# A change to a kernel

A Trainium2 kernel in raw Bass. Each change is traced through the code before it is run; then its result is given, and at the end why.

## The inputs

From the reference program:

~~~python
D_MODEL = 1024
BATCH = 1
SEQ = 256
DEPTH = 2
HEAD_DIM = 64
MIX_WIDTH = D_MODEL
GROUP_WIDTH = MIX_WIDTH // 2
N_HEADS = GROUP_WIDTH // HEAD_DIM
CONV_WIDTH = 31
MOBA_BLOCK = 256
MOBA_TOPK = 3
MOBA_Q_CHUNK = 32
NSA_KV_HEADS = 2
NSA_KV_WIDTH = NSA_KV_HEADS * HEAD_DIM
NSA_CMP_LEN = 32
NSA_CMP_STRIDE = 16
NSA_CMP_HIDDEN = 256
NSA_SEL_BLOCK = 64
NSA_TOPN = 16
NSA_WINDOW = 512
NSA_Q_CHUNK = 64
NSA_FORCE = 1e4
SWA_KV_HEADS = 2
SWA_KV_WIDTH = SWA_KV_HEADS * HEAD_DIM
SWA_WINDOW = 128
BAND_Q_BLOCK = 128
EPS = 1e-6
NEG = -1e30
TINY = 1e-30
EVEN_SIZES = (GROUP_WIDTH, GROUP_WIDTH, GROUP_WIDTH, GROUP_WIDTH, GROUP_WIDTH, GROUP_WIDTH, GROUP_WIDTH)
ODD_SIZES = (GROUP_WIDTH, NSA_KV_WIDTH, NSA_KV_WIDTH, NSA_KV_WIDTH, NSA_KV_WIDTH, NSA_KV_WIDTH,
             NSA_KV_WIDTH, 3 * N_HEADS, GROUP_WIDTH, GROUP_WIDTH, SWA_KV_WIDTH, SWA_KV_WIDTH, GROUP_WIDTH)
EVEN_IN = sum(EVEN_SIZES)
ODD_IN = sum(ODD_SIZES)
DEPTH_2 = 1
RET_HEADS = 4
RET_DK = 256
def setup_inputs(seed=0):
    out = dict(first_inputs(seed))
    for name, value in second_inputs(seed + 1).items():
        if name != "x":
            out[name + "_2"] = value
    return out
def setup_inputs(seed=0):
    import zlib
    import numpy as np
    out = dict(_drawn_inputs(seed))
    spreads = {}
    factors = {'norm_g': 4.363,
     'a_conv_b': 3.586,
     'a_ln_g': 8.0,
     'a_ln_b': 8.0,
     'b_qnorm_g': 8.0,
     'b_knorm_g': 8.0,
     'c_qnorm_g': 8.0,
     'c_knorm_cmp_g': 8.0,
     'c_knorm_slc_g': 8.0,
     'c_knorm_win_g': 8.0,
     'c_pos_k': 8.0,
     'c_pos_v': 35.793,
     'c_k_b1': 8.0,
     'c_k_b2': 37.169,
     'c_v_b1': 35.309,
     'c_v_b2': 22.521,
     'd_qnorm_g': 8.0,
     'd_knorm_g': 8.0,
     'd_sinks': 41.216,
     'norm1_g_2': 5.464,
     'ret_gn_g_2': 37.312,
     'ret_gn_b_2': 36.731,
     'norm2_g_2': 17.156,
     'norm_f_g_2': 24.008,
     'rel_bias_2': 27.355}
    for name, (base, spread) in spreads.items():
        noise = np.random.default_rng([zlib.crc32(name.encode()), seed]).standard_normal(out[name].shape)
        drawn = base * np.exp(spread * noise) if base else spread * noise
        out[name] = jnp.asarray(drawn.astype(out[name].dtype))
    for name, factor in factors.items():
        out[name] = (out[name] * factor).astype(out[name].dtype)
    return out
~~~

## The kernel

This version passes the check below. Parts that the changes do not touch are left out, as marked.

~~~python
import numpy as np
import concourse.bass as bass
from concourse import mybir
from contextlib import ExitStack
F32 = mybir.dt.float32
F32R = mybir.dt.float32r
ALU = mybir.AluOpType
ACT = mybir.ActivationFunctionType
AX = mybir.AxisListType
P = 128
S = 256
TT = S // P
D = 1024
KD = D // P
GW = 512
HD = 64
# ... lines 17 to 29 left out
ADA = 6 * D // P
# ... lines 31 to 34 left out
HALF_LINE = 8
EARLY_AT, LATE_AT = 4096 + HALF_LINE, 16384 + HALF_LINE
EV = dict(uv=0, ug=512, za=1024, bq=1536, bk=2048, bv=2560, zb=3072)
# ... lines 38 to 44 left out
BEFORE_NORM = dict(x2=("ak2_0", "ak2_1"), x3=("f1_0", "f1_1"))
XW, XSTEP = S + 2, S + 16
# ... lines 47 to 66 left out
    own = lambda names: [(n, [n]) for n in names]
# ... lines 68 to 92 left out
GROUPS = [g for g, _ in PLAN]
GROUP_AT = {n: i for i, n in enumerate(GROUPS)}
UNITS_OF = dict(PLAN)
WEIGHTS = list(dict.fromkeys(u for _, us in PLAN for u in us))
WEIGHT_AT = {n: i for i, n in enumerate(WEIGHTS)}
# ... lines 98 to 101 left out
def take_banks():
    bank, uses, last, count = {}, {}, {}, {}
    for n, g in enumerate(BANKED):
        b = min(range(2 if g in TWO else NPP), key=lambda x: last.get(x, -1))
        bank[g], uses[g] = b, count.get(b, 0)
# ... lines 107 to 112 left out
SPLIT = [u for u in WEIGHTS if u in SPLIT_SOON or WEIGHT_AT[u] >= WEIGHT_AT["ak2_0"] and u[:2] != "ad"]
SPLIT_AT = {n: i for i, n in enumerate(SPLIT)}
def unit_shape(u):
    if u in OD_ONE:
        return 8, sum(n for _, n in OD_ONE[u])
# ... lines 118 to 120 left out
def take_slots(units, slots_of):
    at, before, last = [], [], {}
# ... lines 123 to 137 left out
RAW_AT, RAW_BEFORE = take_slots(WEIGHTS, raw_slots_of)
# ... lines 139 to 148 left out
def loads_after():
    out, most = {}, -1
    for u in LOADS:
        before = RAW_BEFORE[WEIGHT_AT[u]]
# ... lines 153 to 201 left out
UNITS = attention_units()
# ... lines 203 to 206 left out
PART = {p: [u for u in range(len(UNITS)) if UNITS[u][0] == p] for p in "bcda"}
STEPS_TO = {p: UNITS[PART[p][-1]][1] + 1 for p in "bcda"}
NORMS = ["x0", "bq0", "bq1", "bk0", "bk1", "x1", "kskw", "qc0", "qc1", "qd0", "cmp", "qd1", "kd", "x2", "x3", "xf"]
NORM_AT = {n: i for i, n in enumerate(NORMS)}
# ... lines 211 to 216 left out
def mixer_kernel(nc, a, out):
    ctx = ExitStack()
    with ctx:
        sems = {}
        def sem(name):
            if name not in sems:
                sems[name] = ctx.enter_context(nc.semaphore(name))
            return sems[name]
        def sb(name, shape, dt=F32):
            return ctx.enter_context(nc.sbuf_tensor(name, shape, dt))
# ... lines 227 to 230 left out
        def fl(ap):
            return ap.rearrange("p k t -> p (k t)")
# ... lines 233 to 235 left out
        xT = sb("xT", [P, KD, S])
# ... lines 237 to 239 left out
        wide = sb("wide", [P, KD * S])
        cols = sb("cols", [P, N_COLS])
        small = sb("small", [P, sum(SMALL.values())])
        mod = sb("mod", [P, ADA])
        gain1 = sb("gain1", [P, KD])
        gain2 = sb("gain2", [P, KD])
# ... lines 246 to 256 left out
        bn = sb("bn", [P, 2, 10])
# ... lines 258 to 314 left out
        x_gain = dict(x2=over("x_gain_two", prob2, HALF_LINE, [P, 2, KD, XSTEP]),
                      x3=over("x_gain_three", arena, 12032 + HALF_LINE, [P, 2, KD, XSTEP]))
# ... lines 317 to 344 left out
        st = ctx.enter_context(nc.psum_tensor("sums", [P, 512], F32))
        sc = [ctx.enter_context(nc.psum_tensor(f"scores{i}", [P, 512], F32)) for i in range(2)]
# ... lines 347 to 353 left out
        proj_ready = sem("proj_ready")
# ... lines 355 to 358 left out
        stream_sq = sem("stream_sq")
        norm_sq, norm_sum = sem("norm_sq"), sem("norm_sum")
        norm_var, norm_sqrt, norm_done = sem("norm_var"), sem("norm_sqrt"), sem("norm_done")
# ... lines 362 to 364 left out
        pv_ready, po_free = sem("pv_ready"), sem("po_free")
# ... lines 366 to 371 left out
        def bank(name):
            return pp[BANK_OF[name]]
# ... lines 374 to 377 left out
        def gain_parts_of(name, k):
            return (KD + 1) * list(BEFORE_NORM).index(name) + k + 2
        def evacuated(name):
            return bank_free[BANK_OF[name]], USES[name] + 1
        def free_of(name):
            return bank_free[BANK_OF[name]]
# ... lines 384 to 399 left out
        class Steps:
# ... lines 401 to 405 left out
            def settle(self):
                self.eng.wait_ge(self.sem, self.n)
        block = ctx.enter_context(nc.Block())
        @block.sync
        def _(sp):
# ... lines 411 to 414 left out
            for u in LOADS[1:]:
                n = WEIGHT_AT[u]
                before = RAW_BEFORE[n]
# ... lines 418 to 469 left out
        def _(pool):
# ... lines 471 to 489 left out
        def _(pe):
# ... lines 491 to 633 left out
            def column_sums(k, first, stop):
                for t in range(TT):
                    at = S * k + P * t
                    last = nc.tensor.matmul(st[:, 2 * t:2 * t + 2], wide[:, at:at + P], ones[:, 0:2], start=first and t == 0,
                                            stop=stop and t == TT - 1)
                return last
# ... lines 640 to 704 left out
            def transposes(u, r):
# ... lines 706 to 708 left out
                before = rounds_before(u) + r - (part != "a")
# ... lines 710 to 772 left out
            def chunk(name, j, half=None, src=None):
# ... lines 774 to 776 left out
                src = h_one if src is None and name not in SPLIT_AT else src
# ... lines 778 to 790 left out
            def attention(units, fill, begun=0):
                for u in units[begun:2]:
                    scores(u)
                for i, u in enumerate(units):
                    if i + 2 < len(units):
                        scores(units[i + 2])
                    before, after = around(fill[i])
# ... lines 798 to 850 left out
            column_sums(0, True, True).then_inc(norm_sum, 1)
# ... lines 852 to 882 left out
            def output(stream, product, fill):
# ... lines 884 to 889 left out
                stream_sums(stream, 3)
                ada(fill[1], lambda: stream_spread(stream))
            def gained_products(name, i, ks):
                u, parts_at = BEFORE_NORM[name][i], x_gain[name]
                whi, wlo = weight(u)
                for k in ks:
                    if i == 0:
                        pe.wait_ge(sem("gain_parts"), gain_parts_of(name, k))
                    for j in range(2):
                        dst, c = pair_bank(i, j)[:, 0:XW], slice(P * j, P * j + P)
                        hi, lo = parts_at[:, 0, k, 0:XW], parts_at[:, 1, k, 0:XW]
                        nc.tensor.matmul(dst, whi[:, k, c], hi, start=k == 0, stop=False)
                        second_half(u, k)
                        nc.tensor.matmul(dst, wlo[:, k, c], hi, start=False, stop=False)
                        last = nc.tensor.matmul(dst, whi[:, k, c], lo, start=False, stop=k == KD - 1)
                if ks[-1] == KD - 1:
                    last.then_inc(proj_ready, 1)
            def around_norm(name, part):
                n = NORM_AT[name]
                assert n == state["norm"]
                pe.wait_ge(sc_free, PART[part][-1] + 1)
                pe.wait_ge(pt_ready, rounds_before(PART[part][-1] + 1))
                pe.wait_ge(po_free, STEPS_TO[part])
# ... lines 913 to 920 stand in the diff
                gained_products(name, 1, range(KD))
            y_of = lambda k: pe.wait_ge(po_free, STEPS_TO["b"] + 2 * (k // 2) + 2) if k % 2 == 0 else None
            def convolved_product(i):
                if i == 0:
                    two_units(("wo0_0", "wo0_1"), convolved(1, 4), state["pair"])
                elif i > 1:
                    project(f"wo0_{i}")
            output("x1", convolved_product, ("ad2", "ad3"))
            project_two(("kcvc", "kskw"), 1)
            split_tokens("vsvw", 2 * P)
            head_sums("kskw")
            project("qc0")
            spread("sp_ks", 0, 1, "kskw")
            spread("sp_kw", 1, 1, "kskw")
# ... lines 935 to 1065 left out
            def merged_product(i):
                if i == 0:
                    ready = lambda k: pe.wait_ge(y_ready, 12 + k // 2 + 1)
# ... lines 1069 to 1085 left out
        def _(act):
            state = dict(hi=0)
            def passing(name, most=len(SPLIT)):
                while state["hi"] < min(len(SPLIT), most):
                    m = state["hi"]
                    v = SPLIT[m]
                    n = WEIGHT_AT[v]
                    old = GROUP_AT["wr0"] - 1 if v in HI_MORE else -1 if HI_BEFORE[m] is None else LAST_READ[SPLIT[HI_BEFORE[m]]]
                    loaded = LOADED_AFTER[v] + (v != "kskw") if v in SPLIT_SOON else max(LOADED_AFTER[v], GROUP_AT["wo1_0"] - 1)
                    if max(old, loaded) >= GROUP_AT[name]:
                        break
                    kt, w = unit_shape(v)
                    if HI_BEFORE[m] is not None:
                        act.wait_ge(proj_ready, LAST_READ[SPLIT[HI_BEFORE[m]]] + 1)
                    elif v in HI_MORE:
                        act.wait_ge(po_free, STEPS_TO["a"])
                    act.wait_ge(raw_in[RAW_AT[n]], raw_target(n))
                    nc.scalar.activation(hi_slots[HI_AT[m]][:, 0:kt * w], raw_slots[RAW_AT[n]][:, 0:kt * w], ACT.Copy) \
                        .then_inc(hi_ready, 1)
                    state["hi"] += 1
            def ready(name, ahead=True):
                if ahead:
                    passing(name)
                act.wait_ge(proj_ready, GROUP_AT[name] + 1)
                return bank(name)
# ... lines 1111 to 1126 left out
            def root(name):
                if name in COLUMNS:
                    act.wait_ge(norm_var, NORM_AT[name] + 1)
                    nc.scalar.activation(rstd_of(name), rstd_of(name), ACT.Sqrt).then_inc(norm_sqrt, 1)
                    return
                if name in STREAM:
                    act.wait_ge(norm_sum, NORM_AT[name] + 1)
                    act.wait_ge(norm_done, NORM_AT[name])
                    nc.scalar.activation(stream_rstd, st[:, 0:4], ACT.Sqrt, bias=eps, scale=1.0 / D).then_inc(norm_sqrt, 1)
                    return
                v = rstd[:, 0:NORM_W.get(name, 512)]
                act.wait_ge(norm_var, NORM_AT[name] + 1)
                nc.scalar.activation(v, v, ACT.Sqrt).then_inc(norm_sqrt, 1)
# ... lines 1140 to 1169 left out
            def transposed_out(u, rounds):
                part, step, br, last_br, at, qt, n = UNITS[u]
                m = 3 if part == "a" else 4
                for r in rounds:
# ... lines 1174 to 1180 left out
                    nc.scalar.activation(pT(u, br, r)[0:w, 0:m, :], cut(transposed(u, r)[0:w, 0:P * m], P), ACT.Copy).then_inc(pt_ready, 1)
            two = lambda t, i: fl(t[:, 2 * i:2 * i + 2])
            hi_of = lambda i: fl(parts[:, 0, 2 * i:2 * i + 2])
            def between(name):
                if name[0] == "z":
# ... lines 1186 to 1188 left out
                    nc.scalar.activation(dst, ready(name)[:], ACT.Tanh, scale=0.5).then_inc(sem("z_tanh"), 1)
                elif name == "L:centre":
                    act.wait_ge(sem("ln_centred"), 1)
                    nc.scalar.activation(wide[:, 1024:2048], fl(yT0[:, 0:4]), ACT.Square).then_inc(sem("ln_sq"), 1)
# ... lines 1193 to 1195 left out
                elif name == "L:scale":
# ... lines 1197 to 1199 left out
                    for c in range(4):
                        if c == 3:
                            convolved_high(Y_ORDER[1])
                        nc.scalar.activation(wide[:, 1024 + S * c:1024 + S * c + S], yT0[:, c, :], ACT.Silu, bias=col("a_ln_b", c),
                                             scale=col("a_ln_g", c)).then_inc(sem("ln_silu"), 1)
# ... lines 1205 to 1215 left out
            def attention(units, fill, begun=0):
                for u in units[begun:1]:
                    exps(u)
                for i, u in enumerate(units):
                    before, after = around(fill[i])
# ... lines 1221 to 1247 left out
            def operand_high(pieces):
                for i, (dst, src, wait) in enumerate(pieces):
                    for w in wait:
                        act.wait_ge(*w)
                    nc.scalar.activation(dst, src, ACT.Copy).then_inc(y_hi, 1)
# ... lines 1253 to 1265 left out
            copy_out("uv1", wide[:, 512:1024])
            copy_out("ug1", tmp[:, 1], fn=ACT.Sigmoid)
            for k in range(KD):
                nc.scalar.activation(parts[:, 0, k, :], h_zero[:, k, :], ACT.Copy).then_inc(sem("h0_high"), 1)
            table(ACT.Sqrt)
            head_squares("bq0", fl(bqT[:, 0:2]))
            head_squares("bq1", fl(bqT[:, 2:4]))
            root("bq0")
            head_squares("bk0", fl(bkT[:, 0:2]))
            root("bq1")
            head_squares("bk1", fl(bkT[:, 2:4]))
            root("bk0")
            root("bk1")
            copy_tokens("bv0", bv[:, :, 0:256])
            copy_tokens("bv1", bv[:, :, 256:512])
            table(ACT.Exp)
            narrow_attention(PART["b"], FILL_B)
# ... lines 1283 to 1302 stand in the diff
            copy_out("kcvc", fl(kcv))
            act.wait_ge(*evacuated("kcvc"))
            for f in range(2):
                for g in range(2):
                    act.dma_start(pairs[HD * f:HD * f + HD, :, g, 0:S - f], kcv[HD * g:HD * g + HD, :, f:S]) \
                        .then_inc(sem("pairs_in"), 16)
            head_squares("kskw", arena[:, L + 2048:L + 2560])
            values = cut(ready("vsvw")[:], S)
            nc.scalar.activation(vs, values[:, :, 0:P], ACT.Copy).then_inc(sem("vs_ready"), 1)
            nc.scalar.activation(vw, values[:, :, P:2 * P], ACT.Copy).then_inc(free_of("vsvw"), 1)
            root("kskw")
            head_squares("qc0", fl(qcT[:, 0:2]))
            head_squares("qc1", fl(qcT[:, 2:4]))
            root("qc0")
            b = cut(ready("vdgt")[:], S)
            nc.scalar.activation(vd, b[:, :, 0:P], ACT.Copy).then_inc(sem("vd_ready"), 1)
            root("qc1")
            nc.scalar.activation(gates, b[:, :, P:P + 24], ACT.Sigmoid).then_inc(free_of("vdgt"), 1)
            def hidden_silu(v, group, bias):
                b = ready(group, False)
                for k in range(2):
                    last = nc.scalar.activation(hid_x[:, v, k, :], b[:, 32 * k:32 * k + 30], ACT.Silu, bias=col(bias, k))
                last.then_inc(free_of(group), 1)
            def hidden_copy(v, group):
                b = ready(group, v == 0)
                nc.scalar.activation(hid_row[:, v, :], b[:, 0:2 * P], ACT.Copy).then_inc(free_of(group), 1)
            hidden_copy(0, "hidk")
            head_squares("qd0", fl(qdT[:, 0:2]))
            hidden_silu(0, "hTk", "c_k_b1")
            hidden_copy(1, "hidv")
            b = ready("kc2", False)
            nc.scalar.activation(kcn, b[:, 0:30], ACT.Identity, bias=col("c_k_b2")).then_inc(free_of("kc2"), 1)
            act.wait_ge(*evacuated("kc2"))
            act.wait_ge(norm_sum, NORM_AT["cmp"])
            nc.scalar.activation(sq[:, 0:30], kcn, ACT.Square).then_inc(norm_sq, 1)
            hidden_silu(1, "hTv", "c_v_b1")
            head_squares("qd1", fl(qdT[:, 2:4]))
            table(ACT.Sqrt)
            root("qd0")
            root("cmp")
            head_squares("kd", kdT)
            root("qd1")
            root("kd")
# ... lines 1346 to 1352 stand in the diff
                if name == "rq0":
                    for i in range(2):
                        for j in range(2):
                            act.wait_ge(sem("pair_scaled"), 2 * i + j + 1)
                            k_out = akT[:, 2, 512 * i + S * j:512 * i + S * j + S]
                            nc.scalar.activation(k_out, k_out, ACT.Identity, bias=pair_shift(i, j)).then_inc(sem("pair_shifted"), 1)
            for i in range(RH):
                passing(f"rv{i}")
                for t in range(TT):
                    copy_out(f"rv{i}:{t}", rv[:, t, RDV * i:RDV * i + RDV])
            def dilated_out(names):
                for name in names:
                    g, i = int(name[2]), int(name[-1])
                    if name[1] == "v":
                        passing(name)
                        for t in range(TT):
                            copy_out(f"{name}:{t}", av[:, g, t, :])
                    else:
                        copy_out(name, (aqT if name[1] == "q" else akT)[:, g, 512 * i:512 * i + 512],
                                 scale=P ** -0.5 if name[1] == "q" else 1.0)
            act.wait_ge(sem("ada_used"), len(ADA_VECTOR))
            for h in range(RH):
                dilated_out(RET_FILL[2 * h])
                passing(RET_FILL[2 * h + 1][0])
                for t in range(TT):
                    act.wait_ge(sem("ret_var"), 2 * h + t + 1)
                    nc.scalar.activation(bn[:, t, 8:9], bn[:, t, 8:9], ACT.Sqrt).then_inc(sem("ret_sqrt"), 1)
                dilated_out(RET_FILL[2 * h + 1])
                for half in range(2):
                    b = ready(f"rt{h}_{half}")
                    for j in range(2):
                        c = 4 * h + 2 * half + j
                        last = nc.scalar.activation(yretT[:, c, :], b[:, S * j:S * j + S], ACT.Identity,
                                                    bias=col("ret_gn_b_2", c), scale=col("ret_gn_g_2", c))
                    last.then_inc(free_of(f"rt{h}_{half}"), 1)
            passing("av2")
            exps(PART["a"][0])
            dilated_out(RET_FILL[8])
            attention(PART["a"], FILL_A, 1)
            merged_high = lambda pieces: operand_high([(hi_of(i), two(mT, i), [(sem("merged"), i + 1)]) for i in pieces])
            for name in BRANCHES:
                if name == BRANCHES[-1]:
                    merged_high(range(3))
# ... lines 1396 to 1402 stand in the diff
            for i in range(16):
                if i < 2:
                    passing(f"f1_{i}")
                    for j in range(2):
                        act.wait_ge(sem("pair_scaled"), 4 + 2 * i + j + 1)
# ... lines 1408 to 1414 left out
                nc.scalar.activation(two(hid_hi, i), tmp[:, i % 2], ACT.Square).then_inc(sem("hid_high"), 1)
            for i in range(8):
                passing(f"f2_{i}")
                stream_squares(i, i + 1, f"f2_{i}")
                if i < KD - 1:
                    gained(i)
            root("xf")
            gained(KD - 1)
            for i in range(4):
                act.wait_ge(h_full, KD * 3 + i + 1)
                act.dma_start(out[:, 512 * i:512 * i + 512], wide[:, 512 * i:512 * i + 512]).then_inc(sem("stored"), 16)
            act.wait_ge(sem("stored"), 64)
        @block.vector
        def _(dve):
            own = Steps(dve, "dve_step")
            V = nc.vector
            def ready(name):
                dve.wait_ge(proj_ready, GROUP_AT[name] + 1)
                return bank(name)
            def variance(name):
                n = NORM_AT[name]
                w = NORM_W.get(name, 512)
                dve.wait_ge(norm_sum, n + 1)
                if name in K_NORMS:
                    V.tensor_scalar(rstd_of(name), st[:, 0:8], 1.0 / HD, EPS, ALU.mult, ALU.add).then_inc(norm_var, 1)
                    return
                if n:
                    dve.wait_ge(norm_done, n)
                if name in Q_NORMS:
                    V.tensor_scalar(rstd_of(name), st[:, 0:8], HD * EPS, None, ALU.add).then_inc(norm_var, 1)
                    return
                V.tensor_scalar(rstd[:, 0:w], st[:, 0:w], 1.0 / HD, EPS, ALU.mult, ALU.add).then_inc(norm_var, 1)
            def inverse(name, w):
                dve.wait_ge(norm_sqrt, NORM_AT[name] + 1)
                own.did(V.reciprocal(rstd[:, 0:w], rstd[:, 0:w]))
                own.settle()
            def stream_norm(name, gain, shift=None, pair=None):
                n = STREAM[name]
                full = lambda k: h_one[:, k, :] if n == 1 else wide[:, S * k:S * k + S]
                def low(k):
                    dve.wait_ge(h_hi, KD * (n - 1) + k + 1)
                    h, hi = full(k), parts[:, 0, k, :].bitcast(F32)
                    if shift is None:
                        V.tensor_tensor(parts[:, 1, k, :], h, hi, ALU.subtract).then_inc(h_ready, 1)
# ... lines 1459 to 1461 left out
                dve.wait_ge(norm_sqrt, NORM_AT[name] + 1)
# ... lines 1463 to 1465 left out
                if name == "xf":
                    for i in range(4):
                        dve.wait_ge(sem("x_gained"), 2 * i + 2)
                        V.tensor_tensor(cut(wide[:, 512 * i:512 * i + 512], S), h32[:, 2 * i:2 * i + 2],
                                        spread.unsqueeze(1).broadcast_to([P, 2, S]), ALU.mult).then_inc(h_full, 1)
                    return
                for k in range(KD):
                    V.scalar_tensor_tensor(full(k), xT[:, k, :], gain[:, k:k + 1], spread, ALU.mult, ALU.mult).then_inc(h_full, 1)
# ... lines 1474 to 1480 left out
                V.tensor_copy(bn[:, 0, 9:10], stream_rstd[:, 0:1]).then_inc(norm_done, 1)
            def head_norm_end(name, src, dst, gain):
                if name in COLUMNS:
                    dve.wait_ge(norm_sqrt, NORM_AT[name] + 1)
                    if name in Q_NORMS:
                        dve.wait_ge(*evacuated(src))
                    V.reciprocal(rstd_of(name), rstd_of(name)).then_inc(norm_done, 1)
# ... lines 1488 to 1490 left out
                dve.wait_ge(*evacuated(src))
                V.scalar_tensor_tensor(dst, dst, col(gain), rstd[:, 0:w], ALU.mult, ALU.mult).then_inc(norm_done, 1)
            def keys_out(group, src, dst, gain):
                dve.wait_ge(*evacuated(src))
                b = ready(group)
                V.scalar_tensor_tensor(dst, b[:, 0:dst.shape[-1]], col(gain), dst, ALU.mult, ALU.mult).then_inc(free_of(group), 1)
            def score_max(u):
# ... lines 1498 to 1502 left out
                if part != "a":
                    dve.wait_ge(norm_done, NORM_AT[f"{'bq' if part == 'b' else 'q' + part}{at}"] + 1)
                if part == "a":
                    for g in range(AG):
                        ins = V.tensor_tensor_reduce(out=e[:, g, 0:n], in0=sc[g // 2][:, S * (g % 2):S * (g % 2) + n],
# ... lines 1508 to 1513 left out
                for i in range(4):
# ... lines 1515 to 1518 left out
                    ins = V.scalar_tensor_tensor(e[:, i, 0:n], sc[f][:, S * bi:S * bi + n],
# ... lines 1520 to 1538 left out
            def normalise(u):
# ... lines 1540 to 1554 left out
                if part == "c":
                    gate = gates[:, qt, 8 * br:8 * br + 8].rearrange("p (f b) -> p f b", f=2)[:, :, 2 * at:2 * at + 2]
# ... lines 1557 to 1560 left out
            def mixed_out(u):
                part, step, br, last_br, at, qt, n = UNITS[u]
                dve.wait_ge(pv_ready, step + 1)
                if part == "a":
                    hi, lo = att_hi[:, at, P * qt:P * qt + P], att_lo[:, at, P * qt:P * qt + P]
# ... lines 1566 to 1570 left out
                gate = dict(b="zb", c="zc", d="zd")[part] + str(at)
# ... lines 1572 to 1589 left out
            def mod_out(name, lo, hi):
                b = cut(ready(name)[:, 0:4 * (hi - lo)], 4)
                for c in range(4):
                    rows = slice(HROW * c, HROW * c + HROW)
                    ins = V.tensor_tensor(mod[rows, lo:hi], b[rows, :, c], col("b_ada_2", lo, hi - lo)[rows], ALU.add)
# ... lines 1595 to 1605 left out
                        .then_inc(sem("gain_ready"), 1)
# ... lines 1607 to 1666 left out
            def operand_low(pieces):
                for dst, src, hi in pieces:
                    state["y"] += 1
                    dve.wait_ge(y_hi, state["y"])
                    V.tensor_tensor(dst, src, hi.bitcast(F32), ALU.subtract).then_inc(y_ready, 1)
# ... lines 1672 to 1676 left out
            for k in range(KD):
                dve.wait_ge(x_in[k // 4], 16)
                V.tensor_scalar(x_scaled[:, k, :], xT[:, k, :], col("norm_g", k), None, ALU.mult).then_inc(sem("x_scaled"), 1)
            dve.wait_ge(first_in, 16)
            own.did(V.tensor_scalar(no_sinks, sinks, -1.0, None, ALU.mult))
            dve.wait_ge(stream_sq, 4)
# ... lines 1683 to 1685 left out
            V.tensor_tensor(wide[:, 0:S], wide[:, 0:S], wide[:, S:2 * S], ALU.add).then_inc(sem("x0_folded"), 1)
# ... lines 1687 to 1692 left out
            for k in range(KD):
                V.tensor_tensor(h_zero[:, k, :], x_scaled[:, k, :], rstd[:, 0:S], ALU.mult).then_inc(h_ready, 1)
            V.tensor_copy(bn[:, 0, 9:10], stream_rstd[:, 0:1]).then_inc(norm_done, 1)
            rows = rstd[:, 0:S].unsqueeze(1).broadcast_to([P, 2, S])
            for name, dst in (("uv0", u_val[:, 0:2]), ("ug0", cut(tmp[:, 0], S))):
                V.tensor_tensor(dst, cut(ready(name)[:], S), rows, ALU.mult).then_inc(free_of(name), 1)
# ... lines 1699 to 1716 left out
            for g in range(AG):
                b = ready(f"dl{g}")
                V.tensor_tensor(line[:, g, :], b[0:AH, 0:LINE], linemask[:, g, :], ALU.add).then_inc(free_of(f"dl{g}"), 1)
            for g in range(AG):
                dve.wait_ge(*evacuated(f"dl{g}"))
            V.tensor_copy(bn[0:AH, 1, 9:10], line[:, 0, 0:1]).then_inc(sem("line_ready"), 1)
# ... lines 1723 to 1742 left out
            own.settle()
            V.tensor_copy(bn[:, 1, 9:10], yT0[:, 0, 0:1]).then_inc(sem("conv_done"), 1)
            score_max(PART["b"][1])
            def conv_end():
                parts_low(yT0, Y_ORDER[:1])
                for c in range(2):
                    y = wide[:, 1024 + 512 * c:1536 + 512 * c]
                    dve.wait_ge(sem("ln_silu"), 2 * c + 2)
                    dve.wait_ge(*evacuated(f"za{c}"))
                    if c == 0:
                        V.scalar_tensor_tensor(two(yT0, c), y, 0.5, tmp[:, c], ALU.mult, ALU.mult).then_inc(sem("y_a_ready"), 1)
                        parts_low(yT0, Y_ORDER[1:2])
                    else:
                        V.tensor_tensor(two(yT0, c), y, tmp[:, c], ALU.mult).then_inc(sem("y_a_ready"), 1)
            narrow_attention(PART["b"], FILL_B, 1, conv_end)
            parts_low(yT0, Y_ORDER[2:])
            ada_out("ad1")
            def fold_squares(name, i):
                if i < 3:
# ... lines 1762 to 1797 stand in the diff
            own.did(V.memset(blocks[:, :, :, 2 * NCMP:HROW], 0.0))
            own.did(V.memset(vcn, 0.0))
            own.settle()
            variance("kskw")
            head_norm_end("kskw", "kskw", None, None)
            dve.wait_ge(sem("pairs_in"), 64)
            for v, pos in enumerate(("c_pos_k", "c_pos_v")):
                for g in range(2):
                    src = pairs[:, v, g, :]
                    ov = bass.AP(src.tensor, src.offset, [list(src.ap[0]), [2, 16], [16, NCMP]])
                    V.tensor_tensor(blocks[:, v, :, NCMP * g:NCMP * g + NCMP], ov,
                                    col(pos, 0, 16).unsqueeze(2).broadcast_to([P, 16, NCMP]), ALU.add) \
                        .then_inc(sem("blocks_ready"), 1)
            keys_out("sp_ks", "kskw", ksT, "c_knorm_slc_g")
            keys_out("sp_kw", "kskw", kwT, "c_knorm_win_g")
# ... lines 1813 to 1817 left out
            b = ready("vc2")
            V.tensor_tensor(vcn[0:NCMP, :], b[0:NCMP, 0:P], vb2, ALU.add).then_inc(free_of("vc2"), 1)
            variance("qd1")
            head_norm_end("qd1", "qd1", None, None)
            dve.wait_ge(*evacuated("vdgt"))
            dve.wait_ge(const_in, 16 * 2)
            score_max(PART["c"][0])
            variance("kd")
            head_norm_end("kd", "kd", None, None)
            score_max(PART["c"][1])
# ... lines 1828 to 1835 stand in the diff
            for c, dst in (("rq", rqT), ("rk", rkT)):
                for h in range(RH):
                    b = ready(f"{c}{h}")
                    own.did(V.tensor_tensor(cut(tmp[:, 0], S), cut(b[:], S), both(cos_t[:]), ALU.mult))
                    own.did(V.tensor_tensor(cut(tmp[:, 1], S), cut(b[:], S), both(sin_t[:]), ALU.mult))
                    own.settle()
                    own.did(V.tensor_tensor(dst[:, 2 * h, :], tmp[:, 0, 0:S], tmp[:, 1, S:], ALU.subtract))
                    V.tensor_tensor(dst[:, 2 * h + 1, :], tmp[:, 1, 0:S], tmp[:, 0, S:], ALU.add).then_inc(free_of(f"{c}{h}"), 1)
                    dve.wait_ge(*evacuated(f"{c}{h}"))
                    if c == "rq" and h == 1:
                        own.did(V.tensor_copy(late_silu, silu_c))
                        own.settle()
            def summed_rows(g):
                used = 2 * (g - 4)
                for k in range(KD):
                    for i in range(2):
# ... lines 1852 to 1863 left out
                        ins = V.scalar_tensor_tensor(total, w, c, total, ALU.mult, ALU.add)
                        if k % 4 == 3:
                            ins.then_inc(sem("ada_used"), 1)
# ... lines 1867 to 1871 left out
            def flipped_sums(g, rows, flip, flipped):
# ... lines 1873 to 1875 left out
                V.tensor_reduce(late_table[:, at:at + 16], cut(flip, HROW), AX.X, ALU.add).then_inc(sem("late_table"), 1)
                dve.wait_ge(sem("late_table"), g - 3)
            def late_half(j):
# ... lines 1879 to 1881 left out
                for k in range(4):
                    for i in range(2):
                        w = wide[:, 512 * k + S * i:512 * k + S * i + S]
                        c, total = late_silu[:, 4 * (j % 2) + k, 0:1], st[:, S * i:S * i + S]
                        if k == 0 and j % 2 == 0:
                            ins = V.tensor_scalar(total, w, c, None, ALU.mult)
                        else:
# ... lines 1889 to 1892 left out
                            ins = V.scalar_tensor_tensor(total, w, c, total, ALU.mult, ALU.add)
                        if k == 3:
                            ins.then_inc(sem("late_used"), 1)
                        else:
                            own.did(ins)
                if j % 2:
                    dve.wait_ge(sem("late_used"), 2 * j + 2)
                    flipped_sums(g, st, tmp[:, 0], sem("late_flipped"))
# ... lines 1901 to 1904 left out
            for h in range(RH):
# ... lines 1906 to 1909 left out
                V.tensor_tensor(e, sc[h % 2][:, 0:LINE], decay[:, h, :], ALU.mult).then_inc(sem("ret_decayed"), 1)
                late_half(2 * h + 1)
                for t, src in enumerate((pt, po)):
# ... lines 1913 to 1917 left out
                    V.tensor_scalar(bn[:, t, 8:9], bn[:, t, 7:8], GN_EPS, None, ALU.add).then_inc(sem("ret_var"), 1)
                for t, src in enumerate((pt, po)):
# ... lines 1920 to 1922 left out
                    if h and t == 0:
                        dve.wait_ge(proj_ready, GROUP_AT[f"rt{h - 1}_1"] + 1)
                    V.tensor_scalar(ron[:, t, :], src[:], bn[:, t, 6:7], bn[:, t, 8:9], ALU.subtract, ALU.mult) \
# ... lines 1926 to 1930 left out
            V.scalar_tensor_tensor(gain2[:], mod[:, 32:40], 1.0, col("norm2_g_2", 0, 8), ALU.add, ALU.mult).then_inc(sem("gain_ready"), 1)
            dve.wait_ge(sem("gain_ready"), 2)
            dve.wait_ge(sem("dil_in"), 16)
            attention(PART["a"], FILL_A)
            for name in BRANCHES:
# ... lines 1936 to 1938 left out
                b = ready(name)
                gate, dst = (gaT, mT) if name[1] == "r" else (gbT, gbT)
                dve.wait_ge(*evacuated(f"g{'a' if name[1] == 'r' else 'b'}{i}"))
                V.tensor_tensor(two(dst, i), b[:], two(gate, i), ALU.mult).then_inc(free_of(name), 1)
                if name != "wr0" and (name[1] == "r" or i == 0):
                    dve.wait_ge(*evacuated(f"wa{i}"))
# ... lines 1945 to 1963 stand in the diff
                dve.wait_ge(sem("hid_high"), i + 1)
# ... lines 1965 to 1971 stand in the diff
    p = np.arange(P)
    slopes = np.power(2.0, -8.0 * np.arange(1, NH + 1) / NH).astype(f)
    dist = (P + p[:, None] - np.arange(S)[None, :]).astype(f)
    lin = -slopes[None, :, None] * dist[:, None, :]
    alibi = np.where(dist[:, None, :] >= 0, lin, -1e30).astype(f)
# ... lines 1977 to 1991 left out
    for g, (win, dil) in enumerate(((128, 1), (512, 4), (2048, 16))):
# ... lines 1993 to 2001 left out
def lay_out(inputs):
    v = {n: np.asarray(inputs[n]) for n in inputs}
    tiles = lambda w: w.reshape(-1, P, w.shape[-1]).transpose(1, 0, 2).reshape(P, -1)
    def unit(u):
# ... lines 2006 to 2033 left out
        if u[:2] == "wo":
            src, c = (v["w_out"][0] if u[2] == "0" else v["w_o_2"][0]), 0
        elif u[:2] == "f1":
            src, c, i = v["w_ff1_2"][0], 0, int(u[3:])
        elif u[:2] in EV:
            src, c = v["e_w_in"][0], EV[u[:2]]
        elif u[:2] in IN2:
            src, c = v["w_in_2"][0], IN2[u[:2]]
        else:
            src, c = v["w_in_2"][0], IN2_ATT + 1536 * int(u[2]) + 512 * "qkv".index(u[1])
# ... lines 2044 to 2056 left out
    small = [(p[:, None] // HD == p[None, :] // HD).astype(np.float32), kw2, tiles(v["c_v_w2"][0]),
             np.broadcast_to(np.tile(v["c_v_b2"].reshape(HD), 2), (P, 2 * HD)), rel]
# ... lines 2059 to 2072 left out
~~~

## The check

Each version is built for the chip and then run in the instruction-level simulator with its race detector on. The run must end, and the outputs must be finite and agree with the reference within bounds. A version can fail by a data race, a semaphore race, a deadlock, NaN or inf, wrong values, a read of memory that it has not written, or a refusal by the build. The simulator fills memory that was never written with NaN and refuses most reads of bytes that still belong to an earlier tile.

## Change 1, to the kernel above

~~~diff
--- before.py
+++ after.py
@@ -913,8 +913,7 @@
                 gained_products(name, 0, range(6))
                 pe.wait_ge(norm_done, n)
                 pe.wait_ge(sem("sq_total"), list(BEFORE_NORM).index(name) + 1)
-                column_sums(0, True, False)
-                column_sums(1, False, True).then_inc(norm_sum, 1)
+                column_sums(0, True, True).then_inc(norm_sum, 1)
                 state["norm"] += 1
                 gained_products(name, 0, range(6, KD))
                 stream_spread(name)
@@ -1283,20 +1282,36 @@
             for c in Y_ORDER[2:]:
                 convolved_high(c)
             table(ACT.Sqrt)
-            def output_squares(layer, stream, gain=None, shift=None):
-                if gain is not None:
-                    hi = x_gain[stream][:, 0]
-                    act.wait_ge(sem("gain_ready"), layer)
-                    act.wait_ge(pv_ready, STEPS_TO["d"]) if layer == 1 else act.wait_ge(proj_ready, GROUP_AT["wr3"] + 1)
-                    nc.scalar.activation(hi[:, :, S:XW], mod[:, shift:shift + KD].unsqueeze(2).broadcast_to([P, KD, 2]), ACT.Copy) \
-                        .then_inc(sem("gain_high"), 1)
+            def output_squares(layer, stream):
                 for i in range(4):
                     passing(f"wo{layer}_{i}")
                     stream_squares(2 * i, 2 * i + 2, f"wo{layer}_{i}")
-                    for k in (2 * i, 2 * i + 1) if gain is not None else ():
-                        nc.scalar.activation(hi[:, k, 0:S], xT[:, k, :], ACT.Copy, scale=gain[:, k:k + 1]).then_inc(sem("gain_high"), 1)
-                if layer == 0:
-                    passing("kcvc", SPLIT_AT["kskw"] + 1)
+                passing("kcvc", SPLIT_AT["kskw"] + 1)
+                root(stream)
+            def output_parts(layer, stream, gain, shift):
+                hi, before = x_gain[stream][:, 0], 4 * (layer - 1)
+                act.wait_ge(sem("gain_ready"), layer)
+                if layer == 1:
+                    act.wait_ge(pv_ready, STEPS_TO["d"])
+                else:
+                    act.wait_ge(proj_ready, GROUP_AT["wr3"] + 1)
+                nc.scalar.activation(hi[:, :, S:XW], mod[:, shift:shift + KD].unsqueeze(2).broadcast_to([P, KD, 2]), ACT.Copy) \
+                    .then_inc(sem("gain_high"), 1)
+                for i in range(4):
+                    name = f"wo{layer}_{i}"
+                    passing(name)
+                    act.wait_ge(sem("x_in_bank"), before + i + 1)
+                    for j in range(2):
+                        k = 2 * i + j
+                        nc.scalar.activation(hi[:, k, 0:S], bank(name)[:, S * j:S * j + S], ACT.Copy, scale=gain[:, k:k + 1]) \
+                            .then_inc(sem("gain_high"), 1)
+                    if i == 0:
+                        act.wait_ge(norm_done, NORM_AT[stream])
+                        nc.scalar.activation(st[:, S:2 * S], bank(name)[:, 0:S], ACT.Square)
+                        nc.scalar.activation(wide[:, S:2 * S], bank(name)[:, S:2 * S], ACT.Square).then_inc(stream_sq, 1)
+                    else:
+                        nc.scalar.activation(wide[:, 512 * i:512 * i + 512], bank(name)[:], ACT.Square).then_inc(stream_sq, 1)
+                    nc.scalar.activation(fl(xT[:, 2 * i:2 * i + 2]), bank(name)[:], ACT.Copy).then_inc(sem("x_stored"), 1)
                 root(stream)
             output_squares(0, "x1")
             high_parts("x1", None)
@@ -1346,7 +1361,7 @@
             table(ACT.Exp)
             narrow_attention(PART["c"] + PART["d"], FILL_CD)
             table(ACT.Sqrt)
-            output_squares(1, "x2", gain1, 0)
+            output_parts(1, "x2", gain1, 0)
             high_parts("x2", 0)
             for name in [f"rq{i}" for i in range(4)] + [f"rk{i}" for i in range(4)]:
                 passing(name)
@@ -1396,7 +1411,7 @@
                 passing(name)
             merged_high(range(3, 4))
             table(ACT.Sqrt)
-            output_squares(2, "x3", gain2, 24)
+            output_parts(2, "x3", gain2, 24)
             high_parts("x3", 24)
             def gained(k):
                 nc.scalar.activation(h32[:, k, :], xT[:, k, :], ACT.Copy, scale=col("norm_f_g_2", k)).then_inc(sem("x_gained"), 1)
@@ -1762,36 +1777,43 @@
                     dve.wait_ge(stream_sq, squares_of(name, 2 * i + 1))
                     a, b = (wide[:, S * k:S * k + S] for k in (2 * i, 2 * i + 1))
                     V.tensor_tensor(a, a, b, ALU.add).then_inc(sem("sq_folded"), 1)
-            def residual(layer, after):
+            def residual(layer):
                 for i in range(4):
                     b = ready(f"wo{layer}_{i}")
                     x = fl(xT[:, 2 * i:2 * i + 2])
+                    if layer == 1:
+                        V.tensor_tensor(b[:], b[:], x, ALU.add).then_inc(sem("x_in_bank"), 1)
+                        gained_low("x2", gain1, i, f"wo1_{i}")
+                        continue
                     V.tensor_tensor(x, b[:], x, ALU.add).then_inc(free_of(f"wo{layer}_{i}"), 1)
-                    after(i)
+                    fold_squares("x1", i)
             def shift_low(name, shift):
                 edge = x_gain[name][:, :, :, S:XW]
                 dve.wait_ge(sem("gain_high"), gain_parts_of(name, -1))
                 V.tensor_tensor(edge[:, 1], mod[:, shift:shift + KD].unsqueeze(2).broadcast_to([P, KD, 2]), edge[:, 0].bitcast(F32),
                                 ALU.subtract).then_inc(sem("gain_parts"), 1)
-            def gained_low(name, gain, i):
+            def gained_low(name, gain, i, src):
+                for j in range(2):
+                    k = 2 * i + j
+                    dve.wait_ge(sem("gain_high"), gain_parts_of(name, k))
+                    V.scalar_tensor_tensor(x_gain[name][:, 1, k, 0:S], bank(src)[:, S * j:S * j + S], gain[:, k:k + 1],
+                                           x_gain[name][:, 0, k, 0:S].bitcast(F32), ALU.mult, ALU.subtract).then_inc(sem("gain_parts"), 1)
                 dve.wait_ge(stream_sq, squares_of(name, 2 * i))
-                if i:
-                    own.settle()
-                    ins = V.tensor_tensor(wide[:, 0:512], wide[:, 0:512], wide[:, 512 * i:512 * i + 512], ALU.add)
-                    if i == 3:
+                for k in (2 * i, 2 * i + 1) if i else (1,):
+                    ins = V.tensor_tensor(wide[:, 0:S] if k == KD - 1 else st[:, S:2 * S], wide[:, S * k:S * k + S], st[:, S:2 * S], ALU.add)
+                    if k == KD - 1:
                         ins.then_inc(sem("sq_total"), 1)
                     else:
                         own.did(ins)
-                for k in (2 * i, 2 * i + 1):
-                    dve.wait_ge(sem("gain_high"), gain_parts_of(name, k))
-                    V.scalar_tensor_tensor(x_gain[name][:, 1, k, 0:S], xT[:, k, :], gain[:, k:k + 1], x_gain[name][:, 0, k, 0:S].bitcast(F32),
-                                           ALU.mult, ALU.subtract).then_inc(sem("gain_parts"), 1)
+                        own.settle()
+                dve.wait_ge(sem("x_stored"), 4 * list(BEFORE_NORM).index(name) + i + 1)
+                V.tensor_copy(bn[:, 1, 9:10], xT[:, 2 * i, 0:1]).then_inc(free_of(src), 1)
             def pair_out(name, i, dst):
                 dve.wait_ge(proj_ready, GROUP_AT[BEFORE_NORM[name][i]] + 1)
                 for j in range(2):
                     own.did(V.tensor_copy(pair_shift(i, j), pair_bank(i, j)[:, S:S + 1]))
                     V.tensor_tensor(dst[:, S * j:S * j + S], pair_bank(i, j)[:, 0:S], rstd[:, 0:S], ALU.mult).then_inc(sem("pair_scaled"), 1)
-            residual(0, lambda i: fold_squares("x1", i))
+            residual(0)
             ada_out("ad2")
             stream_norm("x1", col("norm_g", 8, 8))
             ada_out("ad3")
@@ -1828,8 +1850,7 @@
             normalise(PART["c"][0])
             narrow_attention(PART["c"] + PART["d"], FILL_CD, 1)
             shift_low("x2", 0)
-            residual(1, lambda i: gained_low("x2", gain1, i - 1) if i else None)
-            gained_low("x2", gain1, 3)
+            residual(1)
             stream_norm("x2", gain1[:], shift=0, pair=lambda i: akT[:, 2, 512 * i:512 * i + 512])
             dve.wait_ge(rot_in, 32)
             both = lambda ap: ap.unsqueeze(1).broadcast_to([P, 2, S])
@@ -1945,19 +1966,15 @@
                     dve.wait_ge(*evacuated(f"wr{i}"))
                     V.tensor_tensor(two(mT, i), two(mT, i), two(gbT, i), ALU.add).then_inc(sem("merged"), 1)
             parts_low(mT, range(3, 4))
-            def gated_residual(names, per, gate, after):
-                for i, name in enumerate(names):
-                    b = ready(name)
-                    for j in range(per):
-                        k = per * i + j
-                        ins = V.scalar_tensor_tensor(xT[:, k, :], b[:, S * j:S * j + S], mod[:, gate + k:gate + k + 1], xT[:, k, :],
-                                                     ALU.mult, ALU.add)
-                    ins.then_inc(free_of(name), 1)
-                    if k % 2:
-                        after(k // 2)
+            def gated(dst, src, k, gate):
+                return V.scalar_tensor_tensor(dst, src, mod[:, gate + k:gate + k + 1], xT[:, k, :], ALU.mult, ALU.add)
             shift_low("x3", 24)
-            gated_residual([f"wo2_{i}" for i in range(4)], 2, 16, lambda i: gained_low("x3", gain2, i - 1) if i else None)
-            gained_low("x3", gain2, 3)
+            for i in range(4):
+                b = ready(f"wo2_{i}")
+                for j in range(2):
+                    ins = gated(b[:, S * j:S * j + S], b[:, S * j:S * j + S], 2 * i + j, 16)
+                ins.then_inc(sem("x_in_bank"), 1)
+                gained_low("x3", gain2, i, f"wo2_{i}")
             stream_norm("x3", gain2[:], shift=24, pair=lambda i: tmp[:, i])
             for i in range(16):
                 r = tmp[:, i % 2]
@@ -1965,7 +1982,10 @@
                 own.did(V.tensor_tensor(r, r, r, ALU.mult))
                 own.settle()
                 V.tensor_tensor(two(hid_lo, i), r, two(hid_hi, i).bitcast(F32), ALU.subtract).then_inc(sem("hid_ready"), 1)
-            gated_residual([f"f2_{i}" for i in range(8)], 1, 40, lambda i: fold_squares("xf", i))
+            for k in range(KD):
+                gated(xT[:, k, :], ready(f"f2_{k}")[:, 0:S], k, 40).then_inc(free_of(f"f2_{k}"), 1)
+                if k % 2:
+                    fold_squares("xf", k // 2)
             stream_norm("xf", None)
 def shape_constants():
     f = np.float32
~~~

### Trace

1. The diff, in order.
   - PE `around_norm`: `column_sums(0, True, True)` replaces the two-part sum; it reads `wide[:, 0:256]` and writes `st[:, 0:4]`.
   - ACT: `output_squares` keeps only layer 0. New `output_parts` reads `bank(name)`, writes `hi`, `st[:, 256:512]`, `wide` and `xT`, waits on `x_in_bank`, and increments `gain_high`, `stream_sq` and `x_stored`.
   - ACT calls for x2 and x3 are renamed.
   - DVE `residual` layer 1 adds into the bank in place. `gained_low` reads the bank and folds squares in `st`.
   - The DVE x2 and x3 loops have no lag of one pair. `gated` serves x3 in the bank and f2 in `xT`.

2. Is the one-part column sum the whole sum? ACT at i=0 puts square 0 in `st[:, S:2 * S]` and square 1 in `wide[:, 256:512]`. DVE at i=0 runs k=1 only: st = square 1 + st. At i=1, k=2 and 3 are added into st. At i=3, k=6 goes to st and k=7 goes to `wide[:, 0:S]`. All eight squares are included once. `column_sums(0, ...)` runs t=0 over columns 0:128 and t=1 over 128:256, starting at t=0 and stopping at t=1. The total agrees with the old two-part one.

3. Is the DVE chain through st ordered on its own queue? Every add except k=7 is followed by `own.did(ins)` and `own.settle()`, so the next read of st follows a completion wait. The k=7 add increments `sq_total`, and PE waits for index + 1, that is 1 for x2 and 2 for x3. Closed.

4. Do the counts of `gain_high` and `gain_parts` still fit? `gain_parts_of("x2", k)` is k + 2. ACT increments once for the edge, then once per k, so k=0 gives 2, k=3 gives 5 and k=7 gives 9. For x3 the offset is 9: edge 10, k=0 11, k=7 18. DVE adds one `gain_parts` for the edge and one per k in the same order, which suits the PE waits.

5. The new semaphores. `x_in_bank` for x2 rises 1 to 4, with `before` = 0; for x3 it rises 5 to 8, with `before` = 4. `x_stored` is waited at i + 1 for x2 and 4 + i + 1 for x3, and ACT adds one per pair. Each has one incrementing engine, and each wait names a total that only that engine's ordered increments reach.

6. `stream_sq`: the body of `squares_of` is left out. The removed `gained_low` waited only for `squares_of(name, 2 * i)` before reading both squares of a pair, which fits one increment per pair. `output_parts` also gives one per pair, attached at i=0 to the second Square; the st write before it is on the same strict FIFO queue. Closed as far as the lines show.

7. Can the engines wait in a circle? For pair i, DVE adds into the bank and increments `x_in_bank`. ACT then makes both high parts, the squares and the copy without needing anything further from DVE for that pair. Another wait, `norm_done` at i=0, is 13 for x2 and 14 for x3. The norms through kd, and for x3 the end of `stream_norm("x2")`, precede on DVE. `passing` waits only for groups before `name`. PE gets each bank back after `x_stored`. No cycle appears.

8. Who orders the data in the bank? PE writes it and DVE waits `proj_ready` in `ready`. DVE's in-place add is one PSUM input and one SBUF input, fp32, so it is legal for VectorE. ACT reads after `x_in_bank`. DVE rereads its own result only after `gain_high`, which ACT raises after seeing `x_in_bank`, so the same-engine read after write is covered. `free_of(src)` follows the wait on `x_stored`, which comes after all ACT reads, and also follows DVE's reads in queue order. In x3, the second `gated` carries the increment for both halves.

9. `xT`: DVE reads it in the residual add, then ACT overwrites it after `x_in_bank`. DVE's `stream_norm` reads it after all four `x_stored` waits. The removed `evacuated` wait inside the squares is replaced by `x_in_bank`. The copy into `bn[:, 1, 9:10]` reads `xT` after that wait as well.

10. `st` as a work area: could another engine still be using it when ACT writes at i=0? Before x2, `norm_done` 13 covers the head sums and their readers. Before x3, DVE's `late_half` used both halves of st, but the `x_in_bank` increment comes later on DVE, so ACT follows it. PE's next write to st follows `sq_total`, and ACT's `root` follows `norm_sum`. The PE start flag clears bits, not data, and st columns 256:512 are dead by then.

11. `wide`: ACT writes `wide[:, 256:512]` and later pairs after the same `x_in_bank`. Late weights held there were read by DVE before. DVE writes `wide[:, 0:256]` only at k=7, and the later `stream_norm` write is behind `norm_sqrt`, hence behind PE's read. Some earlier users are in left-out lines.

12. Can ACT and DVE touch one bank at once? After k=0's `gain_high`, DVE reads columns 0:256 of the wo bank while ACT reads 256:512 or the whole bank for squares and the copy. No wait separates these. Both are reads, so no value depends on the order. The Trainium skill, on PSUM bank collisions, says that on silicon read against read in one bank and quadrant also raises the error. The check here is the simulator's race detector, and no printed line shows it counting two reads as a race. This stays an open risk rather than a certain fault.

13. The f2 path: `gated(xT[:, k, :], ready(...)[:, 0:S], k, 40)` is the old instruction with one half, it frees each bank, and `fold_squares` is called on odd k. `gained_low` is defined before `residual(0)` runs. No name is missing.

14. Weighing: sums, counts, in-place writes and bank release all close. The riskiest new access is DVE's read of `bank(src)` beside ACT's. Its data are ordered by `dve.wait_ge(sem("gain_high"), gain_parts_of(name, k))`, and only the read-against-read overlap remains. The forecast is a pass, with a bank conflict as the likeliest failure.

Verdict before the run: it passes the check (chance of passing: 64 in 100).

### Result

The version failed with a data race.

~~~text
PsumBankConflict: PSUM bank conflict (core 0): DVE READ(proj1) and the earlier Activation READ(proj1) both use PSUM bank 1, partitions 0-31, and nothing orders them: the earlier instruction is Activation instruction #252 and engine DVE is only synchronized with Activation instructions through #248.
Prior Instruction I-8559 : ACT Activation out=[dt.float32@xT_set:[[2048, 128], [1, 512]]] in=[dt.float32@proj1_set:[[512, 128], [1, 512]], 0, 1, 0] func=ActivationFunctionType.Copy  update:S[x_stored]++1
Current Instruction I-10147 : DVE TensorScalarPtr wait:S[gain_high]>=2 out=[dt.float32r@x_gain_two_53_set+2176:[[4352, 128], [1, 256]]] in=[dt.float32@proj1_set:[[512, 128], [1, 256]], dt.float32@gain1_set:[[8, 128], [1, 1]], dt.float32@x_gain_two_53_set:[[4352, 128], [1, 256]]] op0=AluOpType.mult reverse0=False op1=AluOpType.subtract reverse1=False apply_transpose=False is_tensor_scalar_addr=False is_scalar_tensor_tensor=True is_tensor_tensor_scan=False negate_second_output=False  update:S[gain_parts]++1
~~~

## Trying a fix

Step 12 found it: DVE's low part reads proj1 after gain_high>=2, while ACT's Copy, instruction #252, also reads bank 1 and DVE knows ACT only through #248. DVE must wait for x_stored before both low parts, which covers every ACT read of x2 and x3 banks.

~~~diff
--- before.py
+++ after.py
@@ -1794,4 +1794,5 @@
                                 ALU.subtract).then_inc(sem("gain_parts"), 1)
             def gained_low(name, gain, i, src):
+                dve.wait_ge(sem("x_stored"), 4 * list(BEFORE_NORM).index(name) + i + 1)
                 for j in range(2):
                     k = 2 * i + j
@@ -1807,5 +1808,4 @@
                         own.did(ins)
                         own.settle()
-                dve.wait_ge(sem("x_stored"), 4 * list(BEFORE_NORM).index(name) + i + 1)
                 V.tensor_copy(bn[:, 1, 9:10], xT[:, 2 * i, 0:1]).then_inc(free_of(src), 1)
             def pair_out(name, i, dst):
~~~

ACT increments x_stored on its last read of each bank and needs nothing from DVE between x_in_bank and that copy, so the earlier wait orders all the reads and closes no circle. The counts stay 1 to 4 and 5 to 8. The remaining risk is a second fault behind this one, in the earlier users of st or wide on left-out lines; the printed waits make a pass likely. Chance of passing: 82 in 100.

The patched version passed the check.

The run confirms that the earlier `x_stored` wait orders the bank reads of x2 and x3; the patched version was not run on a chip. The patch cures the fault. It also holds the `st` folds, which needed only `stream_sq`, behind ACT's copy, and so gives up that overlap. "needs nothing from DVE" is not exact: at i=0 ACT waits for `norm_done`, which DVE has already raised earlier in its queue.

## Why change 1 failed

The deciding rule is that two engines may not use one PSUM bank and quadrant unordered, reads included; the first run's message and the Trainium skill's page on PSUM agree. Before the change, ACT's high part and DVE's low part both read `xT` in SBUF, so neither touched the wo bank.

That page measured ScalarE-read with VectorE-read on one bank and quadrant raising `PSUM_COLLISION`, with colliding readers mostly getting wrong data. On a chip the failing version would meet that error if the two reads overlap (not run).

The trace in hindsight. Step 12 found the exact pair and cited the PSUM page, then set it aside: "no printed line shows it counting two reads as a race". No printed line says that the checker ignores read pairs either, and the page includes reads against reads.

Step 8 is right about the values and the release of the bank. It weighed `gain_high` as covering values and `x_stored` as covering `free_of(src)`; the ACT reads that come after the `gain_high` increment were left to step 12. The patched version puts the `x_stored` wait ahead of DVE's low parts for this reason. Step 14 then ranked a missing order, visible in the code, as a remaining risk under a pass.

Step 12's "no value depends on the order" holds for the simulator's data only; on a chip, the page says, colliding reads mostly return wrong data.

To carry over. When a change makes two engines access one PSUM bank, check that a wait covers the last access of the earlier engine, not just the value needed; an unordered read against a read in one bank and quadrant counts as a conflict.
